# A change to a kernel

A Trainium2 kernel in raw Bass. Each change is traced through the code before it is run; then its result is given, and at the end why.

## The inputs

From the reference program:

~~~python
D_MODEL = 1024
BATCH = 1
SEQ = 512
DEPTH = 1
MIX_WIDTH = D_MODEL
DA_HEADS = 4
DA_QK_DIM = 64
DA_V_DIM = 2 * DA_QK_DIM
DA_WIDTH = DA_HEADS * DA_V_DIM
RET_HEADS = 4
RET_QK_DIM = 64
RET_V_DIM = 2 * RET_QK_DIM
RET_WIDTH = RET_HEADS * RET_V_DIM
Q_BLOCK = 128
RET_CHUNK = 128
EPS = 1e-6
DA_Q_COLS = DA_HEADS * 2 * DA_QK_DIM
DA_K_COLS = DA_HEADS * 2 * DA_QK_DIM
DA_V_COLS = DA_WIDTH
DA_G_COLS = DA_WIDTH
RET_Q_COLS = RET_HEADS * RET_QK_DIM
RET_K_COLS = RET_HEADS * RET_QK_DIM
RET_V_COLS = RET_WIDTH
RET_G_COLS = RET_WIDTH
IN_WIDTH = DA_Q_COLS + DA_K_COLS + DA_V_COLS + DA_G_COLS + RET_Q_COLS + RET_K_COLS + RET_V_COLS + RET_G_COLS
CONV_WIDTH = D_MODEL
CONV_K = 3
N_Q_HEADS = 16
N_KV_HEADS = 4
HEAD_DIM = 64
ATTN_WIDTH = N_Q_HEADS * HEAD_DIM
KV_WIDTH = N_KV_HEADS * HEAD_DIM
WINDOW = 128
BLOCK = 128
N_BRANCHES = 2
NEG_INF = -1e30
IN_COLS = sum(IN_SIZES)
SPLIT_POINTS = tuple(int(c) for c in np.cumsum(IN_SIZES)[:-1])
_drawn_inputs = setup_inputs
def setup_inputs(seed=0):
    out = dict(first_inputs(seed))
    for name, value in second_inputs(seed + 1).items():
        if name != "x":
            out[name + "_2"] = value
    return out
def setup_inputs(seed=0):
    import zlib
    import numpy as np
    out = dict(_drawn_inputs(seed))
    spreads = {}
    factors = {'norm_w': 3.102,
     'q_norm_w': 8.0,
     'k_norm_w': 8.0,
     'lambda_q1': 64.0,
     'lambda_q2': 3.71,
     'lambda_k2': 5.695,
     'subln_w': 8.0,
     'q_norm_g_2': 39.417,
     'k_norm_g_2': 33.595,
     'sinks_2': 64.0,
     'gate_b_2': 64.0,
     'norm_g_2': 3.589}
    for name, (base, spread) in spreads.items():
        noise = np.random.default_rng([zlib.crc32(name.encode()), seed]).standard_normal(out[name].shape)
        drawn = base * np.exp(spread * noise) if base else spread * noise
        out[name] = __import__('jax').numpy.asarray(drawn.astype(out[name].dtype))
    for name, factor in factors.items():
        out[name] = (out[name] * factor).astype(out[name].dtype)
    return out
~~~

## The kernel

This version passes the check below. Parts that the changes do not touch are left out, as marked.

~~~python
from contextlib import ExitStack
import concourse.bass as bass
from concourse import mybir
F32 = mybir.dt.float32
F32R = mybir.dt.float32r
I32 = mybir.dt.int32
ALU = mybir.AluOpType
ACT = mybir.ActivationFunctionType
AXX = mybir.AxisListType.X
P = 128
S = 512
ST = S // P
D = 1024
KC = D // P
EPS = 1e-6
LAMBDA_INIT = 0.8 - 0.6
HD = 64
QK_SCALE = HD ** -0.5
DA_HEADS = 4
RET_HEADS = 4
KV_HEADS = 4
GROUP = 4
TAB = (2 * ST - 1) * P
CENTRE = (ST - 1) * P
BIG = 1e30
R_GATE = 3 * KC
R_KW = R_GATE + 2 * KC
ROWS = R_KW + 5
SLOTS = 4
SPLIT_AHEAD = 3
RSQRT_SEED = 0x5F3759DF
NAT, TRA = "natural", "transposed"
(U_K, U_Q, U_V, U_RQK, U_RV, U_GA, U_GR, U_O0, U_O1, U_KV, U_Q20, U_Q21, U_Z0, U_Z1) = range(14)
U_CONV = 14
U_GATE_A = U_CONV + KC
U_GATE_B = U_GATE_A + KC // 2
U_OUT = U_GATE_B + KC // 2
UNITS = U_OUT + 2
PIECES = 4 * UNITS
CV, CB, CC, CZ, Q2, K2, Z2, G2 = 0, 1024, 2048, 3072, 4096, 5120, 5632, 6656
def unit_columns(u):
    if u < U_CONV:
        return [
            (NAT, [("w_in", 512)]), (NAT, [("w_in", 0)]), (NAT, [("w_in", 1024)]),
            (NAT, [("w_in", 2048)]), (NAT, [("w_in", 2560)]),
            (TRA, [("w_in", 1536 + P * j) for j in range(4)]), (TRA, [("w_in", 3072 + P * j) for j in range(4)]),
            (NAT, [("w_out", 0)]), (NAT, [("w_out", 512)]),
            (NAT, [("w_in_2", K2)]), (NAT, [("w_in_2", Q2)]), (NAT, [("w_in_2", Q2 + 512)]),
            (TRA, [("w_in_2", Z2 + P * j) for j in range(4)]),
            (TRA, [("w_in_2", Z2 + 512 + P * j) for j in range(4)])][u]
    if u < U_GATE_A:
        t = u - U_CONV
        return TRA, [("w_in_2", c + P * t) for c in (CV, CC, CB, CZ)]
    if u < U_OUT:
        t = 2 * ((u - U_GATE_A) % (KC // 2))
        gate, other = (G2, "w_conv_out_2") if u < U_GATE_B else (G2 + D, "w_attn_out_2")
        return TRA, [("w_in_2", gate + P * t), (other, P * t), ("w_in_2", gate + P * t + P), (other, P * t + P)]
    return NAT, [("w_out_2", 512 * (u - U_OUT))]
UNIT = [unit_columns(u) for u in range(UNITS)]
NATURAL_BEFORE = [sum(UNIT[v][0] == NAT for v in range(u)) for u in range(UNITS)]
DA_STEPS = DA_HEADS * ST
WIN_STEPS = ST * KV_HEADS
DA_FIRST = 4 * U_RQK
RET_FIRST = DA_STEPS + 6
RET_NORMS = (RET_FIRST + 3, RET_FIRST + 5, RET_FIRST + 9, RET_FIRST + 11)
WIN_FIRST = 4 * U_Z0 + 5
XD_HOOKS = (7, 8, 9, 10, 15, 16, 17, 18)
TURNS = [("KT", U_Q, 0, 3), ("QT", U_V, 0, 4), ("KT2", U_Q20, 0, 3), ("QT2", U_Q21, 0, 3), ("QT2", U_Z0, 4, 4)]
# ... lines 69 to 94 left out
    for kind, unit, first, later in TURNS:
# ... lines 96 to 152 left out
def tiles_wait(n, half):
    k, phase = divmod(2 * (n - WIN_FIRST) + half, 3)
    return half == 1 and 0 <= k < WIN_STEPS + 2 and phase in (0, 1)
STEPS = {(n, half): steps_after(n, half) for n in range(PIECES) for half in range(2)}
BANK_T_USERS = ("KT", "QT", "TW", "F", "KT2", "QT2", "TP")
T_USE = {}
# ... lines 159 to 162 left out
                T_USE[_step] = len(T_USE)
def tiles_done(n, half):
    u, q = divmod(n, 4)
    if UNIT[u][0] == TRA:
        return [(u, q)] if half == 1 else []
    return [(u, 2 * half), (u, 2 * half + 1)] if q == 3 else []
def build(nc, a):
    with ExitStack() as ctx:
        def sb(name, shape, dt=F32, stack=ctx):
            return stack.enter_context(nc.sbuf_tensor(name, shape, dt))
        def sem(name):
            return ctx.enter_context(nc.semaphore(name))
        w_hi = sb("w_hi", [P, SLOTS, D], F32R)
        landing = ExitStack()
        w_raw = sb("w_raw", [P, SLOTS, D], stack=landing)
        landing.close()
        w_lo = sb("w_lo", [P, SLOTS, D], F32R)
        xt_hi = sb("xt_hi", [P, KC, S], F32R)
        xt_lo = sb("xt_lo", [P, KC, S], F32R)
        ident = sb("ident", [P, P])
        mask = sb("mask", [P, 2 * P])
# ... lines 184 to 195 left out
        half_b = sb("half_b", [P, 16])
# ... lines 197 to 212 left out
        one = ExitStack()
# ... lines 214 to 243 left out
        stage = prob[:].rearrange("p a b s -> p (a b) s")
        two = ExitStack()
        x1 = sb("x1", [P, ST, D], stack=two)
        gT2 = sb("gT2", [P, KC, S], stack=two)
        yc_hi = sb("yc_hi", [P, KC, S], F32R, stack=two)
        yc_lo = sb("yc_lo", [P, KC, S], F32R, stack=two)
        th2 = sb("th2", [P, S], stack=two)
        acc = sb("acc", [P, S], stack=two)
        later = ExitStack()
        o2_hi = sb("o2_hi", [P, KC, S], F32R, stack=later)
        o2_lo = sb("o2_lo", [P, KC, S], F32R, stack=later)
        part = sb("part", [P, KC, S], stack=later)
        later.close()
        turning = ExitStack()
        k_dup = sb("k_dup", [P, ST, S], stack=turning)
# ... lines 259 to 273 left out
        ones = table[:, 1, 0:P]
        diag = (table[:, 1, P:P + S], vt[:])
        pT_hi, pT_lo = (t[:, 6:8, :].rearrange("p c (r q) -> p c r q", r=GROUP) for t in (yc_hi, yc_lo))
        def q2(h):
            if h < 8:
                return q2_stack[:, h, :].rearrange("p (s q) -> p s q", s=ST)
            return (yc_hi if h < 12 else yc_lo)[:, 2:2 + ST, (h % 4) * P:(h % 4 + 1) * P]
        def halves(c):
            return (slice(0, HD), slice(HD, P))[::1 - 2 * c]
        def two_keys(block):
            return score[:].rearrange("p b (h k) -> p h b k", h=2)[:, :, :, block * P:(block + 1) * P]
        def own_scores(rows_):
            return rows_.rearrange("p (h b) k -> p h b k", h=2)
        stage2 = prob2[:].rearrange("p a b s -> p (a b s)").rearrange("p (t s) -> p t s", t=4)
        proj = ctx.enter_context(nc.psum_tensor("proj", [P, SLOTS, S], F32))
        score = ctx.enter_context(nc.psum_tensor("score", [P, 2, S], F32))
        bank_t = ctx.enter_context(nc.psum_tensor("bank_t", [P, S], F32))
        bank_o = ctx.enter_context(nc.psum_tensor("bank_o", [P, S], F32))
        def o2_heads(rows_, odd):
            return bank_o[rows_, :].rearrange("p (c odd q) -> p c odd q", c=2, odd=2)[:, :, odd, :]
# ... lines 294 to 298 left out
        raw_landed = [sem(f"raw_landed{i}") for i in range(SLOTS)]
        hi_done = sem("hi_done")
        w_split = sem("w_split")
        piece_done = sem("piece_done")
        natural_done = sem("natural_done")
        evacuated = [sem(f"evacuated{b}") for b in range(SLOTS)]
# ... lines 305 to 337 left out
        o2_summed = sem("o2_summed")
        o2_gated = sem("o2_gated")
        o2_split = sem("o2_split"); yc_done = sem("yc_done"); merged = sem("merged")
        cv_zero = sem("cv_zero")
        act_chain = sem("act_chain"); dve_chain = sem("dve_chain"); pool_chain = sem("pool_chain")
        out_written = sem("out_written")
        def wait_tile(eng, u, j):
            if UNIT[u][0] == NAT and j < 3:
                eng.wait_ge(natural_done, 3 * NATURAL_BEFORE[u] + j + 1)
            else:
                eng.wait_ge(piece_done, 4 * u + j + 1)
        def wait_evacuated(eng, u, j):
            eng.wait_ge(evacuated[j], u + 1)
        def bank(u, j):
            return proj[:, j, :]
        turn_banks = [bank_t, bank_o]
        xt_banks = [score[:, 0, :], score[:, 1, :], bank_o[:], bank_t[:]]
        xd_banks = xt_banks[0:3]
        N_PARAMS = 18
        block = ctx.enter_context(nc.Block())
        @block.sync
        def _(sp):
            def load_piece(n):
                u, q = divmod(n, 4)
                kind, cols = UNIT[u]
                if kind == NAT:
                    w, c = cols[0]
                    src = a[w][0, 256 * q:256 * q + 256, c:c + 512].rearrange("(k p) c -> p k c", p=P)
                    dst = w_raw[:, n % SLOTS, :].rearrange("p (k c) -> p k c", k=2)
                else:
                    w, c = cols[q]
                    src = a[w][0, :, c:c + P].rearrange("(k p) c -> p k c", p=P)
                    dst = w_raw[:, n % SLOTS, :].rearrange("p (k c) -> p k c", k=KC)
                sp.dma_start(dst, src).then_inc(raw_landed[n % SLOTS], 16)
            for i in range(4):
                cols_i = slice(256 * i, 256 * i + 256)
                sp.dma_start(x_in[:, :, cols_i], a["x"][0, :, cols_i].rearrange("(s p) c -> p s c", p=P)).then_inc(x_landed[i], 16)
                load_piece(i)
            def load_parameters():
                sp.dma_start(rows[0:R_GATE, :], a["conv_w_2"][0].rearrange("k (t p) -> (k t) p", p=P)).then_inc(params, 16)
                sp.dma_start(rows[R_GATE:R_KW, :], a["gate_b_2"].rearrange("o (t p) -> (o t) p", p=P)).then_inc(params, 16)
                for i, w in enumerate(("k_norm_w", "q_norm_w", "k_norm_g_2", "q_norm_g_2")):
                    for h in range(2):
                        sp.dma_start(rows[R_KW + i:R_KW + i + 1, h * HD:(h + 1) * HD], a[w]).then_inc(params, 16)
                sp.dma_start(rows[ROWS - 1:ROWS, :], a["subln_w"]).then_inc(params, 16)
                for i, w in enumerate(("lambda_q1", "lambda_q2", "lambda_k1", "lambda_k2")):
                    sp.dma_start(lam_v[:, i, :], a[w][0, :].partition_broadcast(P)).then_inc(params, 16)
                for i, w in enumerate(("ret_decay_fwd", "ret_decay_bwd")):
                    sp.dma_start(dec[:, 4 * i:4 * i + 4], a[w][0, :].partition_broadcast(P)).then_inc(params, 16)
                sp.dma_start(sink[:], a["sinks_2"][0, :].partition_broadcast(P)).then_inc(params, 16)
            load_parameters()
            for n in range(SLOTS, PIECES):
                sp.wait_ge(piece_done, n - SLOTS + 1)
                load_piece(n)
            for h in range(2):
                for s in range(ST):
                    wait_evacuated(sp, U_OUT + h, s)
                    sp.dma_start(a["out"][0, s * P:(s + 1) * P, h * 512:(h + 1) * 512],
                                 x1[:, s, h * 512:(h + 1) * 512]).then_inc(out_written, 16)
            sp.wait_ge(out_written, 16 * 2 * ST)
        @block.gpsimd
        def _(pool):
            pool.memset(ident[:], 0.0).then_inc(pool_chain, 1)
            pool.wait_ge(pool_chain, 1)
            pool.affine_select(out=ident[:], in_=ident[:], compare_op=ALU.not_equal, fill=1.0, base=0,
                               pattern=[[-1, P]], channel_multiplier=1).then_inc(setup, 1)
            pool.iota(table[:, 0, :].bitcast(I32), pattern=[[1, TAB]], base=-CENTRE, channel_multiplier=-1).then_inc(setup, 1)
            pool.memset(mask[:], 0.0).then_inc(pool_chain, 1)
            pool.wait_ge(pool_chain, 2)
            pool.affine_select(out=mask[:], in_=mask[:], compare_op=ALU.is_ge, fill=BIG, base=P,
                               pattern=[[-1, 2 * P]], channel_multiplier=1).then_inc(pool_chain, 1)
            pool.wait_ge(pool_chain, 3)
            pool.affine_select(out=mask[:], in_=mask[:], compare_op=ALU.is_ge, fill=BIG, base=-1,
                               pattern=[[1, 2 * P]], channel_multiplier=-1).then_inc(setup_mask, 1)
            def round_piece(n):
                slot = n % SLOTS
                pool.wait_ge(raw_landed[slot], 16 * (n // SLOTS) + 16)
                if n >= SLOTS:
                    pool.wait_ge(piece_done, n - SLOTS + 1)
                pool.tensor_scalar(w_hi[:, slot, :], w_raw[:, slot, :], 1.0, 1.0, ALU.mult, ALU.mult).then_inc(hi_done, 1)
            def part_keys(m):
                blocks = [(ALU.is_ge, 0, [[0, GROUP], [1, P]], -1), (ALU.is_ge, -1, [[0, GROUP], [-1, P]], 1)]
                if m < KV_HEADS:
                    blocks = blocks[:1]
                pool.wait_ge(pT_hi_done, m + 1)
                if m:
                    pool.wait_ge(av2_done, m)
                for c, (op, base, pattern, step) in enumerate(blocks):
                    pool.affine_select(out=pT_hi[:, c, :, :], in_=pT[:, 0, :, :], compare_op=op, fill=0.0,
                                       base=base, pattern=pattern, channel_multiplier=step)
                pool.wait_ge(pT_done, m + 1)
                for c, (op, base, pattern, step) in enumerate(blocks):
                    last = pool.affine_select(out=pT_lo[:, c, :, :], in_=pT[:, 1, :, :], compare_op=op, fill=0.0,
                                              base=base, pattern=pattern, channel_multiplier=step)
                last.then_inc(pT_split, 1)
            for n in range(SLOTS - 1):
                round_piece(n)
            for n in range(PIECES):
                for half in range(2):
                    if half == 1 and n + SLOTS - 1 < PIECES:
                        round_piece(n + SLOTS - 1)
                    for kind, m in STEPS[(n, half)]:
                        if kind == "TP":
                            part_keys(m)
        @block.scalar
        def _(act):
            for b, w in enumerate(("norm_w", "norm_g_2")):
                act.dma_start(norm_rows[KC * b:KC * b + KC, :], a[w][0].rearrange("(t p) -> t p", p=P)).then_inc(norms_landed, 16)
            chain = [0]
            def done(ins):
                chain[0] += 1
                ins.then_inc(act_chain, 1)
                act.wait_ge(act_chain, chain[0])
            def take_xt(m):
                b, c = divmod(m, KC)
                act.wait_ge(xt_done, m + 1)
                if m == KC + 4:
                    act.wait_ge(ssq_done, 3 * ST)
                act.activation(x_raw[b][0][:, c, :], xt_banks[c % 4], ACT.Copy, scale=norm_cols[:, m:m + 1]).then_inc(xt_hi_done, 1)
            def row_squares(s):
                for i in range(4):
                    act.wait_ge(x_landed[i], 16)
                act.activation(sq_x[:, s, :], x_in[:, s, :], ACT.Square, accum_out=ssq[:, s:s + 1]).then_inc(ssq_done, 1)
# ... lines 461 to 466 left out
            def square(dst, src, buffers=1):
                if squares[0] >= buffers:
                    act.wait_ge(sq_used, squares[0] - buffers + 1)
                act.activation(dst, src, ACT.Square).then_inc(sq_done, 1)
                squares[0] += 1
            def distance_table(h):
                act.activation(table[:, h % 2, :], diff[:], ACT.Abs, scale=2.0 ** (-8.0 * (h + 1) / DA_HEADS)).then_inc(distance_done, 1)
            last_tanh = ()
            def take_low(m):
                act.wait_ge(av2_done, m + 1)
                if m:
                    act.wait_ge(o2_gated, m)
                for odd in range(2):
                    act.activation(o2_sum[odd * HD:(odd + 1) * HD, :, :], o2_heads(slice(HD, P), odd), ACT.Copy).then_inc(o2_low, 1)
            def take_retention(m):
                act.wait_ge(rt_done, m + 1)
                if m == 6:
                    act.wait_ge(av_done, DA_STEPS)
                dst = rkT[:, m, :] if m < 2 else q_decT[:, m - 2, :] if m < 6 else rqT[:, m - 6, :]
                act.activation(dst, score[:, m % 2, :], ACT.Copy).then_inc(rt_free, 1)
            for n in range(PIECES):
                for half in range(2):
# ... lines 489 to 491 left out
                    for u, j in tiles_done(n, half):
                        if u >= U_CONV and u < U_GATE_A and j in (1, 2):
                            continue
                        if u >= U_GATE_A and (u >= U_OUT or j % 2):
                            continue
                        wait_tile(act, u, j)
                        b = bank(u, j)
# ... lines 499 to 543 left out
                                wait_evacuated(act, u - 1, 1)
                            act.activation(vt[:], b, ACT.Copy).then_inc(evacuated[0], 1)
                        else:
                            if U_CONV < u <= U_GATE_A and last_tanh[0] < U_GATE_A:
                                act.wait_ge(yc_done, u - U_CONV)
                            elif last_tanh:
                                wait_evacuated(act, last_tanh[0], last_tanh[1] + (u >= U_GATE_A))
                            last_tanh = (u, j)
                            if u < U_GATE_A:
                                act.activation(th2[:], b, ACT.Tanh, scale=0.5).then_inc(th_done, 1)
                            else:
                                t = 2 * ((u - U_GATE_A) % (KC // 2)) + j // 2 + (KC if u >= U_GATE_B else 0)
                                act.activation(th2[:], b, ACT.Tanh, bias=half_b[:, t:t + 1], scale=0.5).then_inc(evacuated[j], 1)
                    if (n, half) in ((4 * U_K + 3, 1), (4 * U_Q + 3, 1)):
                        for j in range(ST):
                            wait_evacuated(act, n // 4, j)
                            square((sq, th)[j % 2][:], stage[:, j, :], 2)
# ... lines 561 to 670 left out
        def _(dve):
            chain = [0]
            def done(ins):
                chain[0] += 1
                ins.then_inc(dve_chain, 1)
                dve.wait_ge(dve_chain, chain[0])
# ... lines 677 to 685 left out
            def take_xt_low(m):
                b, c = divmod(m, KC)
                dve.wait_ge(xt_hi_done, m + 1)
                dve.scalar_tensor_tensor(out=x_raw[b][1][:, c, :], in0=xt_banks[c % 4], scalar=norm_cols[:, m:m + 1],
                                         in1=x_raw[b][0][:, c, :].bitcast(F32), op0=ALU.mult, op1=ALU.subtract).then_inc(xt_split, 1)
            def split_piece(n):
                slot = n % SLOTS
                dve.wait_ge(hi_done, n + 1)
                dve.tensor_tensor(w_lo[:, slot, :], w_raw[:, slot, :], w_hi[:, slot, :].bitcast(F32),
                                  ALU.subtract).then_inc(w_split, 1)
            dve.wait_ge(norms_turned, 1)
            dve.tensor_copy(norm_cols[:], bank_t[:, 0:2 * KC]).then_inc(norms_ready, 1)
# ... lines 698 to 732 left out
            def prepare_distances():
                dve.wait_ge(setup, 2)
                dve.tensor_copy(diff[:], table[:, 0, :].bitcast(I32)).then_inc(diff_done, 1)
# ... lines 736 to 745 left out
            def prepare_matrix(h):
                near = diff[:, CENTRE:CENTRE + P]
                done(dve.tensor_scalar(dmat[:, h, :], near, neg_log_b[:, h:h + 1], None, ALU.mult))
                dve.scalar_tensor_tensor(out=dmat[:, h, :], in0=near, scalar=log_g[:, h:h + 1], in1=dmat[:, h, :],
                                         op0=ALU.mult, op1=ALU.min).then_inc(decay_arg, 1)
            sums = [0]
            def head_sums(dst, buf, heads):
                sums[0] += 1
                dve.wait_ge(sq_done, sums[0])
                dve.tensor_reduce(dst, buf.rearrange("p (h d) -> p h d", h=heads), AXX, ALU.add).then_inc(sq_used, 1)
            tanhs = [KC]
            def take_tiles(n, half):
                for u, j in tiles_done(n, half):
# ... lines 759 to 793 left out
                        dve.wait_ge(th_done, tanhs[0])
                        dve.scalar_tensor_tensor(out=gT2[:, 4 * (u - U_Z0) + j, :], in0=th2[:], scalar=1.0, in1=b,
                                                 op0=ALU.add, op1=ALU.mult).then_inc(evacuated[j], 1)
                    elif u in (U_O0, U_O1, U_OUT, U_OUT + 1):
                        if (u, j) == (U_O0, 0):
                            dve.wait_ge(x_again, 16)
                        wait_tile(dve, u, j)
                        h = (u - U_O0) if u <= U_O1 else u - U_OUT
                        xh = x1[:, j, h * 512:(h + 1) * 512]
                        dve.tensor_tensor(xh, b, xh, ALU.add).then_inc(evacuated[j], 1)
                    elif U_CONV <= u < U_GATE_A:
# ... lines 805 to 827 left out
                            done(dve.scalar_tensor_tensor(out=acc[:], in0=acc[:], scalar=0.5, in1=th2[:], op0=ALU.mult, op1=ALU.mult))
                            done(dve.tensor_copy(yc_hi[:, t, :], acc[:]))
                            dve.tensor_tensor(yc_lo[:, t, :], acc[:], yc_hi[:, t, :].bitcast(F32), ALU.subtract).then_inc(yc_done, 1)
                    elif U_GATE_A <= u < U_OUT and j % 2:
                        t = 2 * ((u - U_GATE_A) % (KC // 2)) + j // 2
                        wait_evacuated(dve, u, j - 1)
                        wait_tile(dve, u, j)
                        if u >= U_GATE_B and t:
                            dve.wait_ge(merged, t)
                        dst = part[:, t, :] if u < U_GATE_B else acc[:]
                        dve.scalar_tensor_tensor(out=dst, in0=th2[:], scalar=1.0, in1=b,
                                                 op0=ALU.add, op1=ALU.mult).then_inc(evacuated[j], 1)
                        if u >= U_GATE_B:
                            wait_evacuated(dve, u, j)
                            done(dve.tensor_tensor(acc[:], acc[:], part[:, t, :], ALU.add))
                            done(dve.tensor_scalar(yc_hi[:, t, :], acc[:], 0.5, None, ALU.mult))
                            dve.scalar_tensor_tensor(out=yc_lo[:, t, :], in0=acc[:], scalar=0.5, in1=yc_hi[:, t, :].bitcast(F32),
                                                     op0=ALU.mult, op1=ALU.subtract).then_inc(merged, 1)
            def take_steps(n, half):
                for kind, m in STEPS[(n, half)]:
                    if kind == "XT":
# ... lines 849 to 1040 left out
            for n in range(PIECES):
                for half in range(2):
                    if half == 1 and n + SPLIT_AHEAD < PIECES:
                        split_piece(n + SPLIT_AHEAD)
                    if (n, half) == (4 * U_V + 2, 0):
                        prepare_distances()
                    if n < WIN_FIRST:
                        take_tiles(n, half)
# ... lines 1049 to 1056 left out
        def _(pe):
            def products(out, left, right, first, last):
                pe.matmul(out, left[0], right[0], start=first, stop=False)
                pe.matmul(out, left[0], right[1], start=False, stop=False)
                return pe.matmul(out, left[1], right[0], start=False, stop=last)
# ... lines 1062 to 1072 left out
            def quarters(t):
                return [t[:, c * P:(c + 1) * P] for c in range(4)]
# ... lines 1075 to 1223 left out
            def keep_busy(count):
                for _ in range(count):
                    pe.transpose(bank(U_K, 3)[:, 0:P], ident[:], ident[:])
# ... lines 1227 to 1231 left out
            pe.transpose(bank_t[:, 0:2 * KC], norm_rows[:], ident[0:2 * KC, 0:2 * KC]).then_inc(norms_turned, 1)
            step("XT", 1)
            keep_busy(4)
            for n in range(PIECES):
                u, q = divmod(n, 4)
                slot = n % SLOTS
                if u in (U_KV, U_Q20, U_Q21):
                    left = x_raw[1]
                elif u in (U_O0, U_O1):
                    left = (mix_hi, mix_lo)
                elif u >= U_OUT:
                    left = (yc_hi, yc_lo)
                else:
                    left = (xt_hi, xt_lo)
                if UNIT[u][0] == NAT:
# ... lines 1247 to 1266 left out
                    for e, (kk, s) in enumerate(order):
# ... lines 1268 to 1270 left out
                            pe.wait_ge(xt_split, (KC if u == U_KV else 0) + 2 * q + kk + 1)
                        if u == U_O0 and (s == 0 or q == 3):
                            pe.wait_ge(mixed, 2 * q + kk + 1)
                        if u == U_OUT and (s == 0 or q == 3):
                            pe.wait_ge(merged, 2 * q + kk + 1)
                        if e == 0:
                            pe.wait_ge(w_split, n + 1)
                        k = 2 * q + kk
# ... lines 1279 to 1287 left out
                else:
                    w = [t[:, slot, :].rearrange("p (k c) -> p k c", k=KC) for t in (w_hi, w_lo)]
                    right = left
                    if U_GATE_A <= u < U_OUT and q % 2:
                        right = (yc_hi, yc_lo) if u < U_GATE_B else (o2_hi, o2_lo)
                        if u == U_GATE_A:
                            pe.wait_ge(yc_done, KC)
# ... lines 1295 to 1304 left out
                        if k % 4 == 3:
                            for kind, m in STEPS[(n, k // 4)]:
                                step(kind, m)
_INS = ["x", "norm_w", "w_in", "q_norm_w", "k_norm_w", "lambda_q1", "lambda_k1", "lambda_q2", "lambda_k2", "subln_w",
        "ret_decay_fwd", "ret_decay_bwd", "w_out", "norm_g_2", "w_in_2", "conv_w_2", "q_norm_g_2", "k_norm_g_2",
        "sinks_2", "w_conv_out_2", "w_attn_out_2", "gate_b_2", "w_out_2"]
def kernel(**inputs):
# ... lines 1312 to 1317 left out
    for name in _INS:
        v = _np.ascontiguousarray(inputs[name])
        arrays[f"in_{name}_dram"] = v
        args[name] = nc.dram_tensor(f"in_{name}_dram", v.shape, _mybir.dt.from_np(v.dtype), kind="ExternalInput").ap()
    args["out"] = nc.dram_tensor("out_0_dram", (1, S, D), _mybir.dt.float32, kind="ExternalOutput").ap()
# ... lines 1323 to 1326 left out
~~~

## The check

Each version is built for the chip and then run in the instruction-level simulator with its race detector on. The run must end, and the outputs must be finite and agree with the reference within bounds. A version can fail by a data race, a semaphore race, a deadlock, NaN or inf, wrong values, a read of memory that it has not written, or a refusal by the build. The simulator fills memory that was never written with NaN and refuses most reads of bytes that still belong to an earlier tile.

## Change 1, to the kernel above

~~~diff
--- before.py
+++ after.py
@@ -35,8 +35,23 @@
 U_GATE_A = U_CONV + KC
 U_GATE_B = U_GATE_A + KC // 2
 U_OUT = U_GATE_B + KC // 2
-UNITS = U_OUT + 2
-PIECES = 4 * UNITS
+UNITS = U_OUT
+FINAL = 4 * U_OUT
+GB = [("gate", 0), ("gate", 4), ("out", 0), ("gate", 1), ("out", 4), ("gate", 5), ("out", 1), ("gate", 2),
+      ("out", 5), ("gate", 6), ("out", 2), ("gate", 3), ("gate", 7), ("out", 6), ("out", 3), ("out", 7)]
+MERGE_ORDER = [t for kind, t in GB if kind == "out"]
+(A11, A12, S1, S2, S4, S3, A22) = range(7)
+LEFT = [(0, 0, 0), (0, 4, 0), (1, 4, 256), (1, 0, 0), (1, 4, 0), (1, 0, 256), (0, 4, 256)]
+BANK_OF = [0, 2, 1, 3, 2, 0, 1]
+ADDS = [1, 1, 0, 3, 2, 3, 1]
+PIECES = FINAL + 2 * len(LEFT)
+RING_RAW = {A11: (0, 0), A12: (1, 0), S4: (1, 1)}
+HELD = {S1: 0, S2: 1, S3: 2, A22: 3}
+HELD_BLOCKS = [[(0, 0), (0, 1)], [(0, 0), (0, 1), (1, 1)], [(0, 1), (1, 1)], [(0, 0), (0, 1), (1, 1), (1, 0)]]
+GATHER = [(0, 1), (1, 1), (1, 2), (2, 1), (3, 1), (3, 2), (3, 3)]
+GATHER_AT = FINAL - 2
+def added(product, s, i=0):
+    return 2 * sum(ADDS[:product]) + s * ADDS[product] + i + 1
 CV, CB, CC, CZ, Q2, K2, Z2, G2 = 0, 1024, 2048, 3072, 4096, 5120, 5632, 6656
 def unit_columns(u):
     if u < U_CONV:
@@ -53,9 +68,16 @@
         return TRA, [("w_in_2", c + P * t) for c in (CV, CC, CB, CZ)]
     if u < U_OUT:
         t = 2 * ((u - U_GATE_A) % (KC // 2))
-        gate, other = (G2, "w_conv_out_2") if u < U_GATE_B else (G2 + D, "w_attn_out_2")
-        return TRA, [("w_in_2", gate + P * t), (other, P * t), ("w_in_2", gate + P * t + P), (other, P * t + P)]
-    return NAT, [("w_out_2", 512 * (u - U_OUT))]
+        if u < U_GATE_B:
+            return TRA, [("w_in_2", G2 + P * t), ("w_conv_out_2", P * t), ("w_in_2", G2 + P * t + P), ("w_conv_out_2", P * t + P)]
+        return TRA, [("w_in_2", G2 + D + P * t) if kind == "gate" else ("w_attn_out_2", P * t)
+                     for kind, t in GB[4 * (u - U_GATE_B):4 * (u - U_GATE_B) + 4]]
+def gate_tile(u, j):
+    if u < U_GATE_B:
+        return ("gate", "out")[j % 2], 2 * (u - U_GATE_A) + j // 2
+    return GB[4 * (u - U_GATE_B) + j]
+def gate_place(kind, t):
+    return divmod(4 * U_GATE_B + GB.index((kind, t)), 4)
 UNIT = [unit_columns(u) for u in range(UNITS)]
 NATURAL_BEFORE = [sum(UNIT[v][0] == NAT for v in range(u)) for u in range(UNITS)]
 DA_STEPS = DA_HEADS * ST
@@ -163,6 +185,8 @@
                 T_USE[_step] = len(T_USE)
 def tiles_done(n, half):
     u, q = divmod(n, 4)
+    if n >= FINAL:
+        return []
     if UNIT[u][0] == TRA:
         return [(u, q)] if half == 1 else []
     return [(u, 2 * half), (u, 2 * half + 1)] if q == 3 else []
@@ -177,6 +201,9 @@
         w_raw = sb("w_raw", [P, SLOTS, D], stack=landing)
         landing.close()
         w_lo = sb("w_lo", [P, SLOTS, D], F32R)
+        quarters_of_w = ExitStack()
+        quads = sb("quads", [P, 4, 4, S], stack=quarters_of_w)
+        quarters_of_w.close()
         xt_hi = sb("xt_hi", [P, KC, S], F32R)
         xt_lo = sb("xt_lo", [P, KC, S], F32R)
         ident = sb("ident", [P, P])
@@ -244,7 +271,10 @@
         stage = prob[:].rearrange("p a b s -> p (a b) s")
         two = ExitStack()
         x1 = sb("x1", [P, ST, D], stack=two)
-        gT2 = sb("gT2", [P, KC, S], stack=two)
+        gating = ExitStack()
+        gT2 = sb("gT2", [P, KC, S], stack=gating)
+        gating.close()
+        tanh_b = sb("tanh_b", [P, KC, S], stack=two)
         yc_hi = sb("yc_hi", [P, KC, S], F32R, stack=two)
         yc_lo = sb("yc_lo", [P, KC, S], F32R, stack=two)
         th2 = sb("th2", [P, S], stack=two)
@@ -252,7 +282,11 @@
         later = ExitStack()
         o2_hi = sb("o2_hi", [P, KC, S], F32R, stack=later)
         o2_lo = sb("o2_lo", [P, KC, S], F32R, stack=later)
-        part = sb("part", [P, KC, S], stack=later)
+        summing = ExitStack()
+        part = sb("part", [P, KC, S], stack=summing)
+        summing.close()
+        s_lo = sb("s_lo", [P, KC, S], F32R, stack=later)
+        s_hi = sb("s_hi", [P, KC, S], F32R, stack=later)
         later.close()
         turning = ExitStack()
         k_dup = sb("k_dup", [P, ST, S], stack=turning)
@@ -274,6 +308,16 @@
         ones = table[:, 1, 0:P]
         diag = (table[:, 1, P:P + S], vt[:])
         pT_hi, pT_lo = (t[:, 6:8, :].rearrange("p c (r q) -> p c r q", r=GROUP) for t in (yc_hi, yc_lo))
+        left_parts = ((yc_hi, yc_lo), (s_hi, s_lo))
+        def quad(i, h):
+            return quads[:, i, 2 * h:2 * h + 2, :].rearrange("p k c -> p (k c)")
+        def w_blocks(row, col):
+            return a["w_out_2"][0, 512 * row:512 * row + 512, 512 * col:512 * col + 512].rearrange("(k p) c -> p k c", p=P)
+        def raw_piece(n):
+            product, h = divmod(n - FINAL, 2)
+            if n < FINAL or product in RING_RAW:
+                return w_raw[:, n % SLOTS, :]
+            return quad(HELD[product], h)
         def q2(h):
             if h < 8:
                 return q2_stack[:, h, :].rearrange("p (s q) -> p s q", s=ST)
@@ -340,6 +384,10 @@
         o2_split = sem("o2_split"); yc_done = sem("yc_done"); merged = sem("merged")
         cv_zero = sem("cv_zero")
         act_chain = sem("act_chain"); dve_chain = sem("dve_chain"); pool_chain = sem("pool_chain")
+        quad_landed = [sem(f"quad_landed{i}") for i in range(4)]
+        gathered = [sem(f"gathered{i}") for i in range(4)]
+        s_summed = sem("s_summed"); s_hi_done = sem("s_hi_done"); s_split = sem("s_split")
+        first_tile = sem("first_tile"); p1_copied = sem("p1_copied"); x_added = sem("x_added")
         out_written = sem("out_written")
         def wait_tile(eng, u, j):
             if UNIT[u][0] == NAT and j < 3:
@@ -348,17 +396,30 @@
                 eng.wait_ge(piece_done, 4 * u + j + 1)
         def wait_evacuated(eng, u, j):
             eng.wait_ge(evacuated[j], u + 1)
+        def wait_block(eng, product, s):
+            if s == 0:
+                eng.wait_ge(first_tile, product + 1)
+            else:
+                eng.wait_ge(piece_done, FINAL + 2 * product + 2)
+        def landings(n):
+            return sum(m % SLOTS == n % SLOTS and (m < FINAL or (m - FINAL) // 2 in RING_RAW) for m in range(n + 1))
         def bank(u, j):
             return proj[:, j, :]
         turn_banks = [bank_t, bank_o]
         xt_banks = [score[:, 0, :], score[:, 1, :], bank_o[:], bank_t[:]]
         xd_banks = xt_banks[0:3]
+        block_banks = [[score[:, 0, :], score[:, 1, :]], [bank(U_OUT, 0), bank(U_OUT, 1)], [bank_t[:], bank_o[:]], [bank(U_OUT, 2), bank(U_OUT, 3)]]
         N_PARAMS = 18
         block = ctx.enter_context(nc.Block())
         @block.sync
         def _(sp):
             def load_piece(n):
                 u, q = divmod(n, 4)
+                if n >= FINAL:
+                    product, h = divmod(n - FINAL, 2)
+                    row, col = RING_RAW[product]
+                    sp.dma_start(w_raw[:, n % SLOTS, :].rearrange("p (k c) -> p k c", k=2), w_blocks(row, col)[:, 2 * h:2 * h + 2, :]).then_inc(raw_landed[n % SLOTS], 16)
+                    return
                 kind, cols = UNIT[u]
                 if kind == NAT:
                     w, c = cols[0]
@@ -387,13 +448,22 @@
                 sp.dma_start(sink[:], a["sinks_2"][0, :].partition_broadcast(P)).then_inc(params, 16)
             load_parameters()
             for n in range(SLOTS, PIECES):
+                if n >= FINAL and (n - FINAL) // 2 not in RING_RAW:
+                    continue
+                if n == FINAL:
+                    u, j = gate_place("gate", KC - 1)
+                    sp.wait_ge(piece_done, 4 * u + j + 1)
+                    for i in range(4):
+                        row, col = HELD_BLOCKS[i][0]
+                        sp.dma_start(quads[:, i, :, :], w_blocks(row, col)).then_inc(quad_landed[i], 16)
                 sp.wait_ge(piece_done, n - SLOTS + 1)
                 load_piece(n)
-            for h in range(2):
-                for s in range(ST):
-                    wait_evacuated(sp, U_OUT + h, s)
-                    sp.dma_start(a["out"][0, s * P:(s + 1) * P, h * 512:(h + 1) * 512],
-                                 x1[:, s, h * 512:(h + 1) * 512]).then_inc(out_written, 16)
+            for row, col, product, i in ((0, 0, A12, 0), (0, 1, S4, 0), (1, 1, S3, 0), (1, 0, A22, 0)):
+                for s in range(2):
+                    sp.wait_ge(x_added, added(product, s, i))
+                    t = 2 * row + s
+                    sp.dma_start(a["out"][0, t * P:(t + 1) * P, col * 512:(col + 1) * 512],
+                                 x1[:, t, col * 512:(col + 1) * 512]).then_inc(out_written, 16)
             sp.wait_ge(out_written, 16 * 2 * ST)
         @block.gpsimd
         def _(pool):
@@ -409,12 +479,24 @@
             pool.wait_ge(pool_chain, 3)
             pool.affine_select(out=mask[:], in_=mask[:], compare_op=ALU.is_ge, fill=BIG, base=-1,
                                pattern=[[1, 2 * P]], channel_multiplier=-1).then_inc(setup_mask, 1)
+            def gather(i, step):
+                row, col = HELD_BLOCKS[i][step]
+                if step == 1:
+                    pool.wait_ge(quad_landed[i], 16)
+                else:
+                    pool.wait_ge(gathered[i], 16 * (step - 1))
+                pool.dma_start(quads[:, i, :, :], w_blocks(row, col),
+                               accum_op=ALU.add).then_inc(gathered[i], 16)
             def round_piece(n):
                 slot = n % SLOTS
-                pool.wait_ge(raw_landed[slot], 16 * (n // SLOTS) + 16)
+                product = (n - FINAL) // 2
+                if n < FINAL or product in RING_RAW:
+                    pool.wait_ge(raw_landed[slot], 16 * landings(n))
+                else:
+                    pool.wait_ge(gathered[HELD[product]], 16 * (len(HELD_BLOCKS[HELD[product]]) - 1))
                 if n >= SLOTS:
                     pool.wait_ge(piece_done, n - SLOTS + 1)
-                pool.tensor_scalar(w_hi[:, slot, :], w_raw[:, slot, :], 1.0, 1.0, ALU.mult, ALU.mult).then_inc(hi_done, 1)
+                pool.tensor_scalar(w_hi[:, slot, :], raw_piece(n), 1.0, 1.0, ALU.mult, ALU.mult).then_inc(hi_done, 1)
             def part_keys(m):
                 blocks = [(ALU.is_ge, 0, [[0, GROUP], [1, P]], -1), (ALU.is_ge, -1, [[0, GROUP], [-1, P]], 1)]
                 if m < KV_HEADS:
@@ -439,6 +521,8 @@
                     for kind, m in STEPS[(n, half)]:
                         if kind == "TP":
                             part_keys(m)
+                    if half == 1 and 0 <= n - GATHER_AT < len(GATHER):
+                        gather(*GATHER[n - GATHER_AT])
         @block.scalar
         def _(act):
             for b, w in enumerate(("norm_w", "norm_g_2")):
@@ -492,7 +576,7 @@
                     for u, j in tiles_done(n, half):
                         if u >= U_CONV and u < U_GATE_A and j in (1, 2):
                             continue
-                        if u >= U_GATE_A and (u >= U_OUT or j % 2):
+                        if u >= U_GATE_A and gate_tile(u, j)[0] == "out":
                             continue
                         wait_tile(act, u, j)
                         b = bank(u, j)
@@ -544,6 +628,11 @@
                                 wait_evacuated(act, u - 1, 1)
                             act.activation(vt[:], b, ACT.Copy).then_inc(evacuated[0], 1)
                         else:
+                            if u >= U_GATE_B:
+                                t = gate_tile(u, j)[1]
+                                act.wait_ge(o2_split, KC)
+                                act.activation(tanh_b[:, t, :], b, ACT.Tanh, bias=half_b[:, KC + t:KC + t + 1], scale=0.5).then_inc(evacuated[j], 1)
+                                continue
                             if U_CONV < u <= U_GATE_A and last_tanh[0] < U_GATE_A:
                                 act.wait_ge(yc_done, u - U_CONV)
                             elif last_tanh:
@@ -552,8 +641,18 @@
                             if u < U_GATE_A:
                                 act.activation(th2[:], b, ACT.Tanh, scale=0.5).then_inc(th_done, 1)
                             else:
-                                t = 2 * ((u - U_GATE_A) % (KC // 2)) + j // 2 + (KC if u >= U_GATE_B else 0)
+                                t = gate_tile(u, j)[1]
                                 act.activation(th2[:], b, ACT.Tanh, bias=half_b[:, t:t + 1], scale=0.5).then_inc(evacuated[j], 1)
+                    if n == FINAL + 2 * A11 + 1:
+                        wait_block(act, A11, half)
+                        act.wait_ge(merged, KC)
+                        act.activation((th2, acc)[half][:], block_banks[0][half], ACT.Copy).then_inc(p1_copied, 1)
+                    for u, j in tiles_done(n, half):
+                        if u >= U_GATE_B and gate_tile(u, j)[0] == "out" and gate_tile(u, j)[1] >= 4:
+                            c = gate_tile(u, j)[1] - 4
+                            act.wait_ge(s_summed, c + 1)
+                            for t in (c, c + 4):
+                                act.activation(s_hi[:, t, :], part[:, t, :], ACT.Copy, scale=0.5).then_inc(s_hi_done, 1)
                     if (n, half) in ((4 * U_K + 3, 1), (4 * U_Q + 3, 1)):
                         for j in range(ST):
                             wait_evacuated(act, n // 4, j)
@@ -691,7 +790,7 @@
             def split_piece(n):
                 slot = n % SLOTS
                 dve.wait_ge(hi_done, n + 1)
-                dve.tensor_tensor(w_lo[:, slot, :], w_raw[:, slot, :], w_hi[:, slot, :].bitcast(F32),
+                dve.tensor_tensor(w_lo[:, slot, :], raw_piece(n), w_hi[:, slot, :].bitcast(F32),
                                   ALU.subtract).then_inc(w_split, 1)
             dve.wait_ge(norms_turned, 1)
             dve.tensor_copy(norm_cols[:], bank_t[:, 0:2 * KC]).then_inc(norms_ready, 1)
@@ -794,11 +893,11 @@
                         dve.wait_ge(th_done, tanhs[0])
                         dve.scalar_tensor_tensor(out=gT2[:, 4 * (u - U_Z0) + j, :], in0=th2[:], scalar=1.0, in1=b,
                                                  op0=ALU.add, op1=ALU.mult).then_inc(evacuated[j], 1)
-                    elif u in (U_O0, U_O1, U_OUT, U_OUT + 1):
+                    elif u in (U_O0, U_O1):
                         if (u, j) == (U_O0, 0):
                             dve.wait_ge(x_again, 16)
                         wait_tile(dve, u, j)
-                        h = (u - U_O0) if u <= U_O1 else u - U_OUT
+                        h = u - U_O0
                         xh = x1[:, j, h * 512:(h + 1) * 512]
                         dve.tensor_tensor(xh, b, xh, ALU.add).then_inc(evacuated[j], 1)
                     elif U_CONV <= u < U_GATE_A:
@@ -828,21 +927,69 @@
                             done(dve.scalar_tensor_tensor(out=acc[:], in0=acc[:], scalar=0.5, in1=th2[:], op0=ALU.mult, op1=ALU.mult))
                             done(dve.tensor_copy(yc_hi[:, t, :], acc[:]))
                             dve.tensor_tensor(yc_lo[:, t, :], acc[:], yc_hi[:, t, :].bitcast(F32), ALU.subtract).then_inc(yc_done, 1)
-                    elif U_GATE_A <= u < U_OUT and j % 2:
-                        t = 2 * ((u - U_GATE_A) % (KC // 2)) + j // 2
+                    elif U_GATE_A <= u < U_GATE_B and gate_tile(u, j)[0] == "out":
+                        t = gate_tile(u, j)[1]
                         wait_evacuated(dve, u, j - 1)
                         wait_tile(dve, u, j)
-                        if u >= U_GATE_B and t:
-                            dve.wait_ge(merged, t)
-                        dst = part[:, t, :] if u < U_GATE_B else acc[:]
-                        dve.scalar_tensor_tensor(out=dst, in0=th2[:], scalar=1.0, in1=b,
+                        dve.scalar_tensor_tensor(out=part[:, t, :], in0=th2[:], scalar=1.0, in1=b,
                                                  op0=ALU.add, op1=ALU.mult).then_inc(evacuated[j], 1)
-                        if u >= U_GATE_B:
-                            wait_evacuated(dve, u, j)
-                            done(dve.tensor_tensor(acc[:], acc[:], part[:, t, :], ALU.add))
-                            done(dve.tensor_scalar(yc_hi[:, t, :], acc[:], 0.5, None, ALU.mult))
-                            dve.scalar_tensor_tensor(out=yc_lo[:, t, :], in0=acc[:], scalar=0.5, in1=yc_hi[:, t, :].bitcast(F32),
-                                                     op0=ALU.mult, op1=ALU.subtract).then_inc(merged, 1)
+                    elif u >= U_GATE_B and gate_tile(u, j)[0] == "out":
+                        t = gate_tile(u, j)[1]
+                        wait_evacuated(dve, *gate_place("gate", t))
+                        wait_tile(dve, u, j)
+                        if MERGE_ORDER.index(t):
+                            dve.wait_ge(merged, MERGE_ORDER.index(t))
+                        dve.scalar_tensor_tensor(out=acc[:], in0=tanh_b[:, t, :], scalar=1.0, in1=b,
+                                                 op0=ALU.add, op1=ALU.mult).then_inc(evacuated[j], 1)
+                        wait_evacuated(dve, u, j)
+                        done(dve.tensor_tensor(part[:, t, :], acc[:], part[:, t, :], ALU.add))
+                        done(dve.tensor_scalar(yc_hi[:, t, :], part[:, t, :], 0.5, None, ALU.mult))
+                        dve.scalar_tensor_tensor(out=yc_lo[:, t, :], in0=part[:, t, :], scalar=0.5, in1=yc_hi[:, t, :].bitcast(F32),
+                                                 op0=ALU.mult, op1=ALU.subtract).then_inc(merged, 1)
+                        if t >= 4:
+                            left_sums(t - 4)
+            def left_sums(c):
+                m11, m21, m12, m22 = (part[:, t, r * 256:r * 256 + 256] for t in (c, c + 4) for r in range(2))
+                dve.wait_ge(merged, MERGE_ORDER.index(c + 4) + 1)
+                done(dve.tensor_tensor(m22, m22, m21, ALU.subtract))
+                done(dve.tensor_tensor(m21, m11, m21, ALU.subtract))
+                done(dve.scalar_tensor_tensor(out=m11, in0=m22, scalar=-1.0, in1=m11, op0=ALU.mult, op1=ALU.subtract))
+                dve.scalar_tensor_tensor(out=m12, in0=m12, scalar=-1.0, in1=m11, op0=ALU.mult, op1=ALU.subtract).then_inc(s_summed, 1)
+            def left_lows(c):
+                for i, t in enumerate((c, c + 4)):
+                    dve.wait_ge(s_hi_done, 2 * c + i + 1)
+                    last = dve.scalar_tensor_tensor(out=s_lo[:, t, :], in0=part[:, t, :], scalar=0.5, in1=s_hi[:, t, :].bitcast(F32),
+                                                    op0=ALU.mult, op1=ALU.subtract)
+                last.then_inc(s_split, 1)
+            def add_blocks(product, s):
+                x11, x12, x21, x22 = (x1[:, 2 * row + s, col * 512:(col + 1) * 512] for row in range(2) for col in range(2))
+                p1, p5, p2, p6 = (banks[s] for banks in block_banks)
+                p7, p4, p3 = p1, p5, p2
+                w, v = (th2, acc)[s][:], tanh_b[:, s, :]
+                def add(i, out, one, other, op=ALU.add):
+                    if added(product, s, i) > 1:
+                        dve.wait_ge(x_added, added(product, s, i) - 1)
+                    dve.tensor_tensor(out, one, other, op).then_inc(x_added, 1)
+                if ADDS[product]:
+                    wait_block(dve, product, s)
+                if product == A11:
+                    add(0, x11, x11, p1)
+                elif product == A12:
+                    add(0, x11, x11, p2)
+                elif product == S2:
+                    dve.wait_ge(p1_copied, s + 1)
+                    add(0, w, w, p6)
+                    add(1, v, w, p5)
+                    add(2, x12, x12, v, ALU.subtract)
+                elif product == S4:
+                    add(0, x12, x12, p3, ALU.subtract)
+                    add(1, x22, x22, v, ALU.subtract)
+                elif product == S3:
+                    add(0, x22, x22, p7, ALU.subtract)
+                    add(1, x21, x21, w)
+                    add(2, x21, x21, p7)
+                elif product == A22:
+                    add(0, x21, x21, p4)
             def take_steps(n, half):
                 for kind, m in STEPS[(n, half)]:
                     if kind == "XT":
@@ -1042,6 +1189,12 @@
                 for half in range(2):
                     if half == 1 and n + SPLIT_AHEAD < PIECES:
                         split_piece(n + SPLIT_AHEAD)
+                    if half == 0 and n > 4 * U_GATE_B and n <= FINAL:
+                        u, j = divmod(n - 1, 4)
+                        if u >= U_GATE_B and gate_tile(u, j)[0] == "out" and gate_tile(u, j)[1] >= 4:
+                            left_lows(gate_tile(u, j)[1] - 4)
+                    if n >= FINAL and (n - FINAL) % 2:
+                        add_blocks((n - FINAL) // 2, half)
                     if (n, half) == (4 * U_V + 2, 0):
                         prepare_distances()
                     if n < WIN_FIRST:
@@ -1232,15 +1385,13 @@
             pe.transpose(bank_t[:, 0:2 * KC], norm_rows[:], ident[0:2 * KC, 0:2 * KC]).then_inc(norms_turned, 1)
             step("XT", 1)
             keep_busy(4)
-            for n in range(PIECES):
+            for n in range(FINAL):
                 u, q = divmod(n, 4)
                 slot = n % SLOTS
                 if u in (U_KV, U_Q20, U_Q21):
                     left = x_raw[1]
                 elif u in (U_O0, U_O1):
                     left = (mix_hi, mix_lo)
-                elif u >= U_OUT:
-                    left = (yc_hi, yc_lo)
                 else:
                     left = (xt_hi, xt_lo)
                 if UNIT[u][0] == NAT:
@@ -1271,8 +1422,6 @@
                             pe.wait_ge(xt_split, (KC if u == U_KV else 0) + 2 * q + kk + 1)
                         if u == U_O0 and (s == 0 or q == 3):
                             pe.wait_ge(mixed, 2 * q + kk + 1)
-                        if u == U_OUT and (s == 0 or q == 3):
-                            pe.wait_ge(merged, 2 * q + kk + 1)
                         if e == 0:
                             pe.wait_ge(w_split, n + 1)
                         k = 2 * q + kk
@@ -1288,7 +1437,7 @@
                 else:
                     w = [t[:, slot, :].rearrange("p (k c) -> p k c", k=KC) for t in (w_hi, w_lo)]
                     right = left
-                    if U_GATE_A <= u < U_OUT and q % 2:
+                    if u >= U_GATE_A and gate_tile(u, q)[0] == "out":
                         right = (yc_hi, yc_lo) if u < U_GATE_B else (o2_hi, o2_lo)
                         if u == U_GATE_A:
                             pe.wait_ge(yc_done, KC)
@@ -1305,6 +1454,35 @@
                         if k % 4 == 3:
                             for kind, m in STEPS[(n, k // 4)]:
                                 step(kind, m)
+            for n in range(FINAL, PIECES):
+                slot = n % SLOTS
+                product, h = divmod(n - FINAL, 2)
+                source, chunk, token = LEFT[product]
+                if n == FINAL:
+                    pe.wait_ge(score2_read, WIN_STEPS)
+                w = [t[:, slot, :].rearrange("p (k c) -> p k c", k=2) for t in (w_hi, w_lo)]
+                pe.wait_ge(w_split, n + 1)
+                for e, (kk, s) in enumerate([(kk, s) for kk in range(2) for s in range(2)] if h == 0 else [(kk, s) for s in range(2) for kk in range(2)]):
+                    k = 2 * h + kk
+                    if product in (A11, A12) and s == 0:
+                        pe.wait_ge(merged, MERGE_ORDER.index(chunk + k) + 1)
+                    if product == S1 and s == 0:
+                        pe.wait_ge(s_split, k + 1)
+                    if k == 0:
+                        if product == A12:
+                            pe.wait_ge((pT_split, o2_summed)[s], (WIN_STEPS, 2 * WIN_STEPS)[s])
+                        elif product == S1:
+                            wait_evacuated(pe, U_OUT - 1, s)
+                        elif product == S2:
+                            wait_evacuated(pe, U_OUT - 1, 2 + s)
+                        elif product in (S4, S3, A22):
+                            pe.wait_ge(x_added, added({S4: A12, S3: S2, A22: S2}[product], s, int(product == A22)))
+                    last = products(block_banks[BANK_OF[product]][s], [t[:, chunk + k, token + s * P:token + (s + 1) * P] for t in left_parts[source]],
+                                    [t[:, kk, :] for t in w], k == 0, k == 3)
+                    if e == 3:
+                        last.then_inc(piece_done, 1)
+                    elif h == 1 and e == 1:
+                        last.then_inc(first_tile, 1)
 _INS = ["x", "norm_w", "w_in", "q_norm_w", "k_norm_w", "lambda_q1", "lambda_k1", "lambda_q2", "lambda_k2", "subln_w",
         "ret_decay_fwd", "ret_decay_bwd", "w_out", "norm_g_2", "w_in_2", "conv_w_2", "q_norm_g_2", "k_norm_g_2",
         "sinks_2", "w_conv_out_2", "w_attn_out_2", "gate_b_2", "w_out_2"]
~~~

### Trace

1. Hunks in order.
- Constants: `UNITS = U_OUT` = 30, `FINAL` = 120, `PIECES` = 134. The last projection becomes seven products of 512-deep blocks, and the `GB` units get a new tile order.
- `tiles_done` returns `[]` from 120 on.
- SBUF: `quads` lies over `xt_hi`/`xt_lo`, `tanh_b` over `gT2`, `s_lo` over `part`; `s_hi` is new.
- Semaphores: `quad_landed`, `gathered`, `s_summed`, `s_hi_done`, `s_split`, `first_tile`, `p1_copied`, `x_added`.
- Sync: ring loads, four held loads, new output order.
- Pool: accumulating DMAs, and `round_piece` from `raw_piece`.
- Scalar: tanh into `tanh_b`, a copy of the first product, `s_hi`.
- Vector: merges into `part`, `left_sums`, `left_lows`, `add_blocks`.
- Tensor: a final loop on `score`, `proj`, `bank_t`, `bank_o`.

2. Algebra. Is each output block right? `left_sums` leaves S1 = A22−A21, S3 = A11−A21, S2 = −S1−A11, S4 = −A12−S2. The right sides are S1: B11+B12; S2: B11+B12+B22; S3: B12+B22; A22: all four; S4: B22.
- w = P1+P6 = A21B11 − A22B11 + (A21−A22−A11)(B12+B22).
- v = w+P5 = −A11B12 − A11B22 + (A21−A22)B22.
- x12 gets −v−P3 = A11B12+A12B22.
- x22 gets −v−P7 = A21B12+A22B22.
- x21 gets w+P7+P4 = A21B11+A22B21.
- x11 gets P1+P2.

All four agree. The 0.5 enters both `yc_hi`/`yc_lo` and `s_hi`/`s_lo`, so the scales agree too.

3. Indices. `part[:, t, r*256...]` for t in (c, c+4), r in 0, 1 yields A11, A21, A12, A22, as unpacked. `LEFT` puts S1 at (4, 256), S2 at (0, 0), S4 at (4, 0), S3 at (0, 256): the slots overwritten. Left slices are [128,128], right slices [128,512], and the output is one bank. `start` is k==0 and `stop` k==3, with s=0 and s=1 in different banks.

4. Ring slots. Pieces 120–123 and 128–129 are ring loads. For n=128, slot 0 has m=0..120 (31 loads) plus 128, so `landings` gives 32 and the wait is 512; sync issues exactly 32 there. The load of 128 waits `piece_done` 125, so piece 124 has left slot 0's `w_lo`. For 124, `w_hi` is rewritten after `piece_done` 121.

5. Held blocks. Do they overwrite live `xt`? `quads` is 4·4·512·4 = 32768 bytes, exactly the two 16384-byte `xt` tensors. The last gate is GB index 12, piece 116; sync waits `piece_done` 117 before the held loads. Later tiles of unit 29 take `o2_hi`/`o2_lo`.

6. Gathers run at n=118..124. `(0,1)` is issued at 118, and piece 124 is rounded at 121 with `gathered[0]` ≥ 16. `(1,2)` is issued at 120; piece 126 at 123 needs 32. `(2,1)` is at 121; piece 130 at 127 needs 16. `(3,3)` is at 124; piece 132 at 129 needs 48. Each accumulate waits for the preceding landing. The Trainium skill's DMA page ties accumulation to GpSimd and warns that an accumulate beside another access loses data; `pool.wait_ge(gathered[i], 16 * (step - 1))` and the `quad_landed` wait meet that. Vector reads `quads` after `hi_done`, which follows the gather wait.

7. Gate phase. Scalar waits `o2_split` ≥ KC before writing over `gT2`. The producers are left out; the windows end near piece 80 while the first gate of this group is piece 104, so no cycle shows. `MERGE_ORDER` is 0,4,1,5,2,6,3,7, so c always precedes c+4. After out 4, vector runs `left_sums(0)`, scalar makes `s_hi` 0 and 4, and vector runs `left_lows(0)` at the next half 0. The last is out 7 at 119, with `left_lows(3)` at n=120, inside `n <= FINAL`.

8. Does `s_lo` destroy `part` early? `s_lo[:, t, :]` has the same bytes as `part[:, t, :]`. It is written only after `s_hi_done` reaches 2c+i+1, and the write is elementwise in place. `left_sums` of another c touches other tiles. The dependent operations inside have `done` between them.

9. Counts. With `ADDS` = 1,1,0,3,2,3,1, `added` runs A11 1,2; A12 3,4; S2 5–7 and 8–10; S4 11,12 and 13,14; S3 15–17 and 18–20; A22 21,22. Vector calls in this order and each add waits for the one before, so no wait can be met by a later add. Outputs wait for the final add of each block: 3/4, 11/13, 15/18, 21/22.

10. Bank reuse. A12 into `bank_t`/`bank_o` waits `pT_split` 16 and `o2_summed` 32 (the latter's increments are left out). S1 and S2 wait `evacuated` ≥ 30 on banks 0–3, and unit 29 increments each once. S4 waits 3/4, after P2 is read. S3 into `score` waits 5/8, which follow both the x11 add and `p1_copied`. A22 waits 6/9, after P5 is read.

11. Deadlock? Before the add at n=121, splits reach 123. Before S2's add at 127, splits reach 129. `split_piece(132)` at n=129 needs Pool past `piece_done` 129, hence piece 128, which needs only additions 3/4. Piece 130 needs 5/8 and 132 needs 6/9, all made at 127. The chain advances.

12. The p1 copy. Scalar waits `first_tile` 1 and reads `score[:, 0, :]`; vector's `add(0, x11, x11, p1)` waits the same and reads the same bank. Nothing orders these two reads. The Trainium skill's PSUM page counts scalar and vector reads of one bank and quadrant at the same time as a collision. Both are reads, so no value changes by ordering; whether the race detector counts two reads is not shown by the code. This stays open as the chief risk.

13. Scalar overwrites `th2` and `acc` after `merged` 8, past vector's last use of them. `v` in `tanh_b[:, 0:2, :]` is written in product S2, after every merge has read it.

14. Space. `later` grows 48 to 64 KiB per partition through `s_hi`, while `tanh_b`, `s_lo` and `quads` reuse old bytes. The printed lines do not give the total, so it cannot be formed.

15. Weighing. Algebra, slots, counts and reuse waits all close. The riskiest new access is the pair of reads in step 12; the refill of that bank is closed by `dve.wait_ge(p1_copied, s + 1)` ahead of the S3 wait. Two unordered reads are a possible bank conflict rather than a certain one, and space is a lesser unknown. The forecast is a pass, with a reported bank conflict as the likeliest failure.

Verdict before the run: it passes the check (chance of passing: 66 in 100).

### Result

The version failed with a data race.

~~~text
PsumBankConflict: PSUM bank conflict (core 0): DVE READ(score) and the earlier Activation READ(score) both use PSUM bank 4, partitions 0-31, and nothing orders them: the earlier instruction is Activation instruction #506 and engine DVE is only synchronized with Activation instructions through #505.
Prior Instruction I-1902 : ACT Activation wait:S[merged]>=8 out=[dt.float32@th2_set:[[512, 128], [1, 512]]] in=[dt.float32@score_set:[[1024, 128], [1, 512]], 0, 1, 0] func=ActivationFunctionType.Copy  update:S[p1_copied]++1
Current Instruction I-3923 : DVE TensorTensor wait:S[first_tile]>=1 out=[dt.float32@x1_set:[[4096, 128], [1, 512]]] in=[dt.float32@x1_set:[[4096, 128], [1, 512]], dt.float32@score_set:[[1024, 128], [1, 512]]] op=AluOpType.add  update:S[x_added]++1
~~~

## Trying a fix

Step 12 found this fault: vector I-3923, waiting only `first_tile` 1, and scalar I-1902, which raises `p1_copied`, both read `score` in PSUM bank 4. The A11 add must wait for `p1_copied` at `s + 1`; scalar has no other final-block read to order.

~~~diff
--- before.py
+++ after.py
@@ -974,4 +974,5 @@
                     wait_block(dve, product, s)
                 if product == A11:
+                    dve.wait_ge(p1_copied, s + 1)
                     add(0, x11, x11, p1)
                 elif product == A12:
~~~

Each vector read of `score` now follows the scalar copy of the same half. The copy needs only `first_tile` 1 or `piece_done` 122 and `merged` 8, all raised without an A11 add, so no cycle arises. Counts and space stay as they were. The main risk is a second fault behind the first, in the accumulating DMAs, the overlaid tensors or the unprinted waits; the retraced printed counts close. Chance of passing: 83 in 100.

The patched version passed the check.

The run confirms that ordering Vector's A11 read behind the Scalar copy clears the check; the patched version was not run on a chip. The patch cures the fault. It gives up only the overlap of the two reads, which was itself the fault. The same wait in the S2 branch is now redundant. Making Scalar wait for `x_added` at `half + 1` before its copy would order the pair too.

## Why change 1 failed

The Trainium skill's PSUM page sets the rule: two engines may not use one bank × quadrant at the same time, reads against reads included. Before the change Scalar skipped the final units through `u >= U_OUT or j % 2`, so Vector alone read their banks. On a chip an overlap reports `PSUM_COLLISION`, status 1004, and mostly returns wrong data; both reads of a half wait for the same `first_tile` or `piece_done` count, and no wait keeps one from starting before the other has finished, so they can overlap (not run).

The trace in hindsight. Step 12 found the exact pair, then left it open because "whether the race detector counts two reads is not shown by the code". The page it cited had already settled that the pair is a fault on the chip: a Scalar read with a Vector read is listed among the pairs that raise the error. Its remark that "no value changes by ordering" also missed that colliding reads return wrong data.

Step 15 then called the conflict "possible" rather than certain. The missing order does not depend on the schedule. The refill wait that step 15 named protects the later S3 write and has no bearing on the pair of reads.

The sums in steps 4, 6, 9 and 11 stand on recount. The space question of step 14 is closed by the pass of the patched version, which leaves the tensors as they were.

To carry over. When a change makes a second engine read a PSUM bank, look for a wait, or a chain of waits through other instructions, that orders the two reads. Two engines reading one bank × quadrant at the same time conflict just as a read and a write do, and a wait that guards only the later refill does not order them.
